# A change to a kernel

A Trainium2 kernel in Tile. Each change is traced through the code before it is run; then its result is given, and at the end why.

## The inputs

From the reference program:

~~~python
D_MODEL = 1024
BATCH = 1
SEQ = 1024
DEPTH = 1
GRID_W = 64
CTX_LEN = 256
NA_HEADS = 8
NA_HEAD_DIM = 64
NA_WIN_H = 8
NA_WIN_W = 16
RET_HEADS = 4
RET_QK_DIM = 128
RET_V_DIM = 256
RET_CHUNK = 128
D_FF = int(math.ceil(8 * D_MODEL / 3 / 128)) * 128
CONV_W = 3
ROPE_BASE = 10000.0
EPS = 1e-6
NA_W = NA_HEADS * NA_HEAD_DIM
RET_QK_W = RET_HEADS * RET_QK_DIM
RET_V_W = RET_HEADS * RET_V_DIM
IN_SPLITS = [NA_W, NA_W, NA_W, RET_QK_W, RET_QK_W, RET_V_W, RET_V_W, D_MODEL, D_MODEL]
IN_COLS = sum(IN_SPLITS)
IN_OFFSETS = [int(o) for o in np.cumsum(IN_SPLITS)[:-1]]
kernel_name = "hybrid_natten_retention_convffn_dit"
_drawn_inputs = setup_inputs
def setup_inputs(seed: int = 0) -> dict:
    key = jax.random.key(seed)
    ks = jax.random.split(key, 20)
    def nrm(k, shape, s):
        return jax.random.normal(k, shape, jnp.float32) * s
    base_decay = jnp.asarray(np.log(1.0 - 2.0 ** (-5.0 - np.arange(RET_HEADS))), jnp.float32)
    return {
        "x": nrm(ks[0], (BATCH, SEQ, D_MODEL), 1.0),
        "c": nrm(ks[1], (BATCH, D_MODEL), 1.0),
        "ctx": nrm(ks[2], (BATCH, CTX_LEN, D_MODEL), 1.0),
        "c_ctx": nrm(ks[3], (D_MODEL,), 1.0),
        "w_ada": nrm(ks[4], (DEPTH, D_MODEL, 6 * D_MODEL), 0.5 * D_MODEL ** -0.5),
        "b_ada": nrm(ks[5], (DEPTH, 6 * D_MODEL), 0.01),
        "norm1_g": 1.0 + nrm(ks[6], (DEPTH, D_MODEL), 0.01),
        "w_in": nrm(ks[7], (DEPTH, D_MODEL, IN_COLS), D_MODEL ** -0.5),
        "na_rpb": nrm(ks[8], (DEPTH, NA_HEADS, 2 * NA_WIN_H - 1, 2 * NA_WIN_W - 1), 0.1),
        "ret_log_decay_fwd": base_decay[None] * (1.0 + nrm(ks[9], (DEPTH, RET_HEADS), 0.05)),
        "ret_log_decay_bwd": base_decay[None] * (1.0 + nrm(ks[10], (DEPTH, RET_HEADS), 0.05)),
        "w_proj_na": nrm(ks[11], (DEPTH, NA_W, D_MODEL), NA_W ** -0.5),
        "w_proj_ret": nrm(ks[12], (DEPTH, RET_V_W, D_MODEL), RET_V_W ** -0.5),
        "w_out": nrm(ks[13], (DEPTH, D_MODEL, D_MODEL), D_MODEL ** -0.5),
        "norm2_g": 1.0 + nrm(ks[14], (DEPTH, D_MODEL), 0.01),
        "w_up": nrm(ks[15], (DEPTH, D_MODEL, 2 * D_FF), D_MODEL ** -0.5),
        "conv_w": nrm(ks[16], (DEPTH, CONV_W, 2 * D_FF), CONV_W ** -0.5),
        "conv_b": nrm(ks[17], (DEPTH, 2 * D_FF), 0.01),
        "w_down": nrm(ks[18], (DEPTH, D_FF, D_MODEL), D_FF ** -0.5),
        "final_norm_g": 1.0 + nrm(ks[19], (D_MODEL,), 0.01),
    }
def setup_inputs(seed=0):
    import zlib
    import numpy as np
    out = dict(_drawn_inputs(seed))
    spreads = {}
    factors = {'b_ada': 5.403,
     'norm1_g': 8.0,
     'na_rpb': 8.0,
     'norm2_g': 8.0,
     'conv_b': 8.0,
     'final_norm_g': 5.673}
    for name, (base, spread) in spreads.items():
        noise = np.random.default_rng([zlib.crc32(name.encode()), seed]).standard_normal(out[name].shape)
        drawn = base * np.exp(spread * noise) if base else spread * noise
        out[name] = __import__('jax').numpy.asarray(drawn.astype(out[name].dtype))
    for name, factor in factors.items():
        out[name] = (out[name] * factor).astype(out[name].dtype)
    return out
~~~

## The kernel

This version passes the check below. Parts that the changes do not touch are left out, as marked.

~~~python
from contextlib import nullcontext
import concourse.bass as bass
import concourse.tile as tile
from concourse import mybir
from concourse._compat import with_exitstack
from concourse.masks import make_identity
F32 = mybir.dt.float32
F32R = mybir.dt.float32r
AF = mybir.ActivationFunctionType
ALU = mybir.AluOpType
AX = mybir.AxisListType
PSUM = bass.MemoryType.PSUM
DRAM = bass.MemoryType.DRAM
P = 128
D = 1024
KB = D // P
T = 1024
# ... lines 18 to 35 left out
def tile_hybrid_layer(ctx, tc: tile.TileContext, io, dbg=None):
    nc = tc.nc
    vec, act, pool, pe, sync = nc.vector, nc.scalar, nc.gpsimd, nc.tensor, nc.sync
    def sb(name, side, bufs=1):
        return tc.alloc_tile_pool(name=name, bufs=bufs, side=side, reuse_waits="tile")
    def ps(name, side, bufs=1):
        return tc.alloc_tile_pool(name=name, bufs=bufs, side=side, space=PSUM, reuse_waits="tile")
    dram = tc.alloc_tile_pool(name="dram", bufs=1, space=DRAM)
# ... lines 44 to 52 left out
    d_gate = dram.tile([2 * KB, 2, P, 512], F32, name="d_gate")
    d_pn = dram.tile([KB, 2, P, 512], F32, name="d_pn")
# ... lines 55 to 76 left out
    wpool = sb("wstream", "left")
    def split(hi, lo, src, lo_eng=None):
        act.copy(hi, src)
        (lo_eng or vec).tensor_tensor(lo, src, hi.bitcast(F32), ALU.subtract)
    def rawload(src, pin=lambda ins: ins):
        raw = wpool.tile([P, 512], F32, tag="raw", bufs=3, name="raw")
        pin(sync.dma_start(raw, src))
        return raw
    def wtile():
        return wpool.tile([P, 2, 512], F32R, tag="wc", bufs=6, name="wc")
    def wload(src, lo_eng=None, into=None):
        raw = rawload(src)
        wc = into if into is not None else wtile()
        split(wc[:, 0], wc[:, 1], raw, lo_eng)
        return wc
# ... lines 92 to 104 left out
        for _ in chain(out, wcs, hi, lo):
# ... lines 106 to 112 left out
    hxpool = sb("hx", "left")
    hcpool = sb("hc", "right")
    hx = [{}, {}]
# ... lines 116 to 130 left out
    def s_tile(tag, bufs, n=D):
# ... lines 132 to 143 left out
    def low(grid, half, kb, dt):
        p, n = (hxpool, 512) if grid else (hcpool, C)
        return p.tile([P, n], dt, tag=f"low{half}{kb}", name="low")
    for kb in (*range(KB // 2, KB), *range(KB // 2)):
        for half in range(2):
            hx[0][kb, half] = hxpool.tile([P, 512], F32R, tag=f"high{half}{kb}", name="hx0")
            xT[True, kb, half] = low(True, half, kb, F32)
    for kb in range(KB):
# ... lines 152 to 158 left out
        for _ in range(n):
            pe.transpose(to, ident, ident)
    def transp(tb, kbs, tags=None, idle=0):
        grid, half, i = tb < NTB, tb // 4 % 2 if tb < NTB else 0, tb % 4 if tb < NTB else tb - NTB
        for n, kb in enumerate(kbs):
# ... lines 164 to 169 left out
    copy = {"act": act.copy, "vec": vec.tensor_copy}
# ... lines 171 to 177 left out
        return x if (grid, half, kb) in moved else tps[grid, half, kb][:, : x.shape[-1]]
# ... lines 179 to 182 left out
        act.activation(h, turned(grid, half, kb), AF.Identity, bias=sh, scale=a)
    def mod_v(grid, half, kb, v=None):
# ... lines 185 to 190 left out
        (hx if grid else hc)[1][kb, half] = lo
# ... lines 192 to 208 left out
    def load_ag(g, q):
        ag[g, q] = s_tile("x", 19)
        sync.dma_start(ag[g, q], io["w_ada1g"][sum(QS[:g]) + q])
# ... lines 212 to 223 left out
    def ag_ev(g, eng):
        arow_s[g] = s0.tile([P, 256], F32, tag="arow", bufs=1, name="arow")
        copy[eng](arow_s[g], arow[g][:, 0:256])
# ... lines 227 to 237 left out
        for kb in GROUPS[g]:
# ... lines 239 to 241 left out
    first = [[wtile() for _ in range(2)] for _ in range(3)]
    cx, ca = {}, {}
    fraw = {}
    def load_f(half, t):
        fraw[half, t] = s_tile("fr", 6, 512)
        sync.dma_start(fraw[half, t], io["w_qkv"][0, t, half])
    def split_hi(half, t):
        act.copy(first[t][half][:, 0], fraw[half, t])
    def split_lo(half, t):
        vec.tensor_tensor(first[t][half][:, 1], fraw[half, t], first[t][half][:, 0].bitcast(F32), ALU.subtract)
    def first_mm(half, kb):
        xh, xl = hxs(0, half)(kb), hxs(1, half)(kb)
        if kb == 0:
            ch[half] = [p_tile(f"c{half}") for _ in range(3)]
# ... lines 256 to 264 left out
    def mm_tile():
        return pmm.tile([P, 512], F32, tag="mm", bufs=2, name="mm")
    gate_list = [(db, br) for db in range(KB) for br in range(2)]
    spilled = {}
    fill = []
    def gate_load():
        g = gate_list[len(fill)]
        fill.append(g)
        return g, [wload(io["w_gate"][g[0], g[1], i]) for i in range(2)]
    def gate_fill(p, tag, bufs, g, wg):
        db, br = g
        for half in range(2):
            m = mm_tile()
            yield from chain(m, wg, hxs(0, half), hxs(1, half), STEP)
            t = p.tile([P, 512], F32, tag=tag, bufs=bufs, name="gs")
            act.copy(t, m)
            act.dma_start(d_gate[db * 2 + br, half], t)
            if half:
                spilled[g] = True
# ... lines 284 to 292 left out
    def load_block(pr, t):
        return [wload(io["w_qkv"][pr, t, i]) for i in range(2)]
# ... lines 295 to 301 left out
    class Pair:
        def __init__(self, pr):
            self.pr = pr
            self.qS = [na.tile([P, T], F32R, tag=f"qS{h}", bufs=2, name=f"qS{h}") for h in range(2)]
            self.kH = [na.tile([P, NK], F32R, tag=f"kH{h}", bufs=2, name=f"kH{h}") for h in range(2)]
            self.kL = kls[pr % 2]
            self.vT = na.tile([P, NK], F32, tag="vT", bufs=1, name="vT")
            self.moved = [0, 0]
        def evac_hi(self, t, half, h, m):
# ... lines 311 to 313 left out
            elif t == 2:
                act.copy(self.vT[:, T:NK] if half == 2 else local(self.vT, half), m[:, :C] if half == 2 else flat8(m))
            elif half < 2:
                act.copy(local(self.kH[h][a], half), flat8(m[a]))
# ... lines 318 to 320 left out
            else:
                act.copy(self.kH[h][a, T:NK], m[a, :C])
# ... lines 323 to 325 left out
        def evac_lo(self, t, half, h, m):
# ... lines 327 to 330 left out
            elif half < 2:
# ... lines 332 to 339 left out
        def proj(self, blocks, t, half):
            m = mm_tile()
# ... lines 342 to 347 left out
        def values(self):
            self.V = na.tile([P, NJ + NCB, 2, 2, HD], F32R, tag="V", bufs=1, name="V")
            for g0, n in ((0, 4), (4, 4), (8, 2)):
# ... lines 351 to 354 left out
                act.copy(hi, tp[:, :n])
                vec.tensor_tensor(self.V[:, g0 : g0 + n, :, 1, :], tp[:, :n], hi.bitcast(F32), ALU.subtract)
        def load_bias(self):
            self.bias = []
            for h in range(2):
                t = na.tile([P, 896], F32, tag="bias", bufs=2, name="bias")
                sync.dma_start(t, io["na_bias"][self.pr * 2 + h])
                self.bias.append(t)
    class Unit:
# ... lines 364 to 370 left out
        def scores(self):
            j, nl, nt, k0, pair = self.j, self.nl, self.nt, self.g0 * P, self.pair
            boff = 0 if j == 0 else (640 if j == NJ - 1 else 256)
            sl = [pna.tile([P, 512], F32, tag="sl", bufs=2, name="sl") for _ in range(2)]
            sc = pna.tile([P, 2, 512], F32, tag="sc", bufs=1, name="sc")[:, :, :C]
            self.st = st = na.tile([P, 16], F32, tag="st", bufs=3, name="st")
            self.Pm = Pm = [na.tile([P, 640], F32, tag="P", bufs=2, name="P") for _ in range(2)]
# ... lines 378 to 393 left out
            vec.reciprocal(rcol[:, pair.pr, :, j], st[:, 12:14])
        def transp(self, part):
            if part == 0:
                self.PT = [na.tile([P, 5, 2, P], F32R, tag="PT", bufs=2, name="PT") for _ in range(2)]
                for h in range(2):
# ... lines 399 to 402 left out
                    act.copy(PT[:, 0:4, 0], tp)
                    vec.tensor_tensor(PT[:, 0:4, 1], tp, PT[:, 0:4, 0].bitcast(F32), ALU.subtract)
            elif self.nch == 5:
# ... lines 406 to 408 left out
                for h in range(2):
                    PT = self.PT[h]
                    act.copy(PT[:, 4, 0], tp[:, h])
                    vec.tensor_tensor(PT[:, 4, 1], tp[:, h], PT[:, 4, 0].bitcast(F32), ALU.subtract)
        def values(self):
# ... lines 414 to 419 left out
            act.copy(rs, R[:, :, P : 2 * P])
            vec.tensor_tensor(rs, R[:, :, 0:P], rs, ALU.add)
        def output(self):
            pr, cs = self.pair.pr, slice(self.j * P, (self.j + 1) * P)
            o = d_ona[pr].rearrange("(h d) q -> d h q", h=2)[:, :, cs]
            if pr * NJ + self.j < NPAIR * NJ - 1:
# ... lines 426 to 429 left out
    def ada_load():
        w = na.tile([P, D], F32, tag="aw", bufs=2, name="aw")
        sync.dma_start(w, io["w_ada2"][len(ada2)])
# ... lines 433 to 437 left out
        late(vec.scalar_tensor_tensor(w, w, 1.0, cs2, ALU.mult, ALU.mult, accum_out=col[:, 16 + i : 17 + i]))
        if i + 2 < 32:
            ada_load()
    KH = KB // 2
# ... lines 442 to 460 left out
    def gate_jobs():
        return weight_jobs(d_g, [io["w_rg"][h] for h in range(RH)] + [io["w_gate"][db] for db in range((NA_FILL + RET_FILL) // 2, KB)])
    def pret_jobs():
        return weight_jobs(d_p, [io["w_pret"].rearrange("(b n) i p x -> n b i p x", b=2)[n] for n in range(KH)])
    def up_jobs():
        return weight_jobs(d_s, [io["w_up"][seq[n]] for n in range(PRE)])
    def down_jobs(j0, j1):
        for j in range(j0, j1):
            b = {(r, c): io["w_down"][c, NH * r + j] for r in range(2) for c in range(2)}
            yield [d_w[j, c] for c in range(4)], b[0, 0], b[0, 1], b[1, 1], b[1, 0]
    def puts(it, src, n):
        late(pool.tensor_copy(tick, src))
        for _ in range(n):
# ... lines 474 to 476 left out
    def load_ex():
        cst["lg"] = const("lg", [P, 2, RH])
        sync.dma_start(ex, io["expo"])
# ... lines 480 to 497 left out
    def next_load(i):
        nraw[i] = rawload(io["w_qkv"][1, 0, i])
    def next_hi(i):
        nxt[i] = place if i else wtile()
        act.copy(nxt[i][:, 0], nraw[i])
    def next_lo(i):
        vec.tensor_tensor(nxt[i][:, 1], nraw[i], nxt[i][:, 0].bitcast(F32), ALU.subtract)
    def next_mm(half, part):
        if part == 0:
            m = mt[1, 0, half] = mm_tile()
# ... lines 508 to 517 left out
    with tc.manual_schedule():
# ... lines 519 to 819 left out
        for shape, dt, tag, bufs in (
            ([P, 896], F32, "bias", 2),
            ([P, 16], F32, "st", 3),
            ([P, 640], F32, "P", 2),
            ([P, NJ + NCB, 2, 2, HD], F32R, "V", 1),
            ([P, 5, 2, P], F32R, "PT", 2),
# ... lines 826 to 880 left out
    def prefetch(pr, t):
        if pr < NPAIR:
            blocks[pr, t] = load_block(pr, t)
        elif len(fill) < NA_FILL:
            gates.append(gate_load())
    def filler():
        for pr in range(1, NPAIR):
            if pr > 1:
                pairs.append(Pair(pr))
            for t in range(3):
                for half in (0, 1, 2) if t else (0, 1) if pr > 1 else ():
                    yield from pairs[pr].proj({t: blocks[pr, t]}, t, half)
                prefetch(pr + 1, t)
        while gates:
            g = gates.pop(0)
# ... lines 896 to 917 left out
        live = i < NPAIR * NJ
# ... lines 919 to 949 left out
    for it in (pieces, hx_sum):
        for _ in it:
# ... lines 952 to 955 left out
    act.copy(rrow[: 2 * NPAIR * NJ, 0], rt_ps[: 2 * NPAIR * NJ, :P])
# ... lines 957 to 964 left out
    sync.dma_start(cosT, io["rope"])
    Dm = rc.tile([P, RH, P], F32, name="Dm")
    def decay_masks():
        dtab = rt.tile([P, 4, P], F32, tag="nrm", bufs=2, name="dtab")
        sync.dma_start(dtab, io["dtab"])
# ... lines 970 to 977 left out
    class Head:
        def __init__(self, h):
# ... lines 980 to 986 left out
            self.wr = {}
            for kb in (4, 5, 0, 1, 6, 7, 2, 3) if h > 1 else self.kbs:
                t = rt.tile([P, 2, 512], F32R, tag="wx", bufs=6, name="wx") if kb >= (KH if h else 6) else None
                self.wr[kb] = wload(io["w_ret"][h, kb], into=t)
# ... lines 991 to 997 left out
        def front(self, i):
            src, tb = (hcp, i) if i < NCB else (hxp, self.order[i - NCB])
            c0 = P if i < NCB else 0
            m = mm_tile()
            for n, kb in enumerate(self.kbs):
                xh, xl = src(0, kb, tb * P, P), src(1, kb, tb * P, P)
                w = self.wr[kb]
# ... lines 1005 to 1009 left out
            act.copy(v[:, 0], m[:, 256:512])
# ... lines 1011 to 1013 left out
            if i < NCB:
                act.copy(r0f[:, 1], m[:, P : 2 * P])
# ... lines 1016 to 1025 left out
        def turn(self, i):
# ... lines 1027 to 1033 left out
            act.copy(qkt[:, 0], tp)
            vec.tensor_tensor(qkt[:, 1], tp, qkt[:, 0].bitcast(F32), ALU.subtract)
        def state(self, i):
# ... lines 1037 to 1039 left out
            need = {NCB: (self.ci,), NCB + NTB - 1: (self.oi,)}.get(i, (0, 1))
# ... lines 1041 to 1061 left out
            if n > 0:
                d = rt.tile([P, DV], F32, tag=f"ds{tb}", bufs=1, name="ds")
                act.copy(d, dS[:, self.oi])
                self.dss[tb] = d
        def mix_a(self, n):
# ... lines 1067 to 1070 left out
            for i, s in ((self.ci, self.sts[tb]), (self.oi, run)):
                act.copy(SS[:, 0, i], s)
# ... lines 1073 to 1083 left out
            split(A[:, 0], A[:, 1], A0[:, 0])
# ... lines 1085 to 1102 left out
        def mix_c(self, n):
# ... lines 1104 to 1109 left out
            act.copy(ot, tp)
# ... lines 1111 to 1125 left out
    def shares():
        for half in range(2):
            for pr in range(NPAIR):
                o, r = (rt.tile([P, 512], F32, tag="nrm", bufs=2, name=n) for n in ("osum", "rrep"))
                part = lambda t: t.rearrange("p (j x) -> p j x", j=NJ)
                late(sync.dma_start(part(o), local(d_ona[pr], half)))
                for h in range(2):
                    late(sync.dma_start(r[h * HD : h * HD + HD], d_r[half, pr, h : h + 1].to_broadcast([HD, 512])))
# ... lines 1134 to 1136 left out
                late(act.copy(hi, perm(o, 8)))
                late(vec.tensor_tensor(lo, perm(o, 8), hi.bitcast(F32), ALU.subtract))
                yield
                for w, t in enumerate((hi, lo)):
                    late(act.dma_start(d_on[w, half, pr].rearrange("p (r j c) -> p r j c", j=NJ, c=8), t.bitcast(F32)))
                yield
    def slot(main, mix, head=None, i=None):
# ... lines 1144 to 1155 left out
        for _ in main:
# ... lines 1157 to 1179 left out
    def tail():
        for _ in range(RET_FILL):
# ... lines 1182 to 1185 left out
    def pieces_of(it, n):
        for _ in range(n):
# ... lines 1188 to 1193 left out
    wpn = {db: [wload(io["w_pna"][db, 0])] for db in (*range(KH, KB), 0, 1)}
    for it in (tl, gate_sums, pret_sums):
        for _ in it:
# ... lines 1197 to 1207 left out
    KH = KB // 2
    def g_ps(name):
        return pg.tile([P, 512], F32, tag="g", bufs=6, name=name)
# ... lines 1211 to 1214 left out
    def hx_sums(k):
        b = {}
        for i, half in ((0, 1), (0, 0), (1, 1), (1, 0)):
# ... lines 1218 to 1225 left out
        for c, src in (("T2", b22), ("T1", b11), ("T3", b12), ("T4", b21)):
            late(act.copy(hxT[c][0][:, k], src))
            late(vec.tensor_tensor(hxT[c][1][:, k], src, hxT[c][0][:, k].bitcast(F32), ALU.subtract))
        yield
    for half in range(2):
        for pr in range(NPAIR):
            for w in range(2):
                sync.dma_start(ona[half][w][:, pr].bitcast(F32), d_on[w, half, pr])
    def open3(out, ah, al, bh, bl, first, last):
        for n, (a, b) in enumerate(((ah, bh), (ah, bl), (al, bh))):
            pe.matmul(out, a, b, start=first and n == 0, stop=last and n == 2, skip_group_check=True)
    class Seven:
        loaded = False
        def load(self):
            self.loaded = True
            self.a21, self.a22, self.a11, self.a12 = [self.raw(self.src[b, i]) for b, i in ((1, 0), (1, 1), (0, 0), (0, 1))]
            self.s1, self.s2, self.s3, self.s4 = (self.raw(None) for _ in range(4))
# ... lines 1243 to 1248 left out
        def weights(self, a):
            w = wtile()
            split(w[:, 0], w[:, 1], a)
            return w
        def prod(self, bank, a, c, first, last):
            w = a if a.shape[1] == 2 else self.weights(a)
            for k, (xh, xl) in enumerate(self.moving(c)):
                open3(bank, w[:, 0, k * P : (k + 1) * P], w[:, 1, k * P : (k + 1) * P], xh, xl, first and k == 0, last and k == KH - 1)
# ... lines 1257 to 1259 left out
        def step(self, n):
            if n == 0:
# ... lines 1262 to 1264 left out
                self.p1, self.u2, self.u3 = (self.tmp() for _ in range(3))
                self.prod(self.X, self.a11, "B11", True, False)
                act.copy(self.p1, self.X)
            elif n == 1:
                self.prod(self.Y, self.s2, "T2", True, False)
                vec.tensor_tensor(self.u2, self.p1, self.Y, ALU.subtract)
            elif n == 2:
                self.prod(self.Z, self.s1, "T1", True, False)
            elif n == 3:
                self.fetch(1, 1)
                self.prod(self.Y, self.s3, "T3", False, False)
                vec.tensor_tensor(self.u3, self.Y, self.p1, ALU.subtract)
                self.add(1, 1, self.u3, self.Z, ALU.subtract)
            elif n == 4:
# ... lines 1279 to 1281 left out
            elif n == 5:
                self.fetch(1, 0)
                self.prod(self.Y, self.a22, "T4", False, True)
                self.add(1, 0, self.Y, self.p1, ALU.subtract)
            else:
                self.fetch(0, 1)
                self.prod(self.Z, self.s4, "B22", False, True)
                self.add(0, 1, self.Z, self.u2, ALU.add)
    HALVES = {"B11": (0, 0), "B21": (KH, 0), "B22": (KH, 1)}
    def interleaved(n0, n):
        return [(i, k) for _, i, k in sorted((7 * i + 2 * k, i, k) for i in range(n0, n) for k in range(7))]
    rows = {}
    class Gates(Seven):
        def __init__(self, kind, n):
            self.kind, self.n = kind, n
            w = io["w_rg" if kind == "ret" else "w_gate"]
            self.src = {(b, i): w[n, b, i] for b in range(2) for i in range(2)}
            self.c = {}
        def load(self):
            n = self.n + (0 if self.kind == "ret" else RH - nsp)
            self.loaded = True
            self.a11, self.s2, self.s1, self.s3, self.a12, self.a22, self.s4 = map(self.raw, (self.src[0, 0], d_g[n, 1], d_g[n, 0], d_g[n, 2], self.src[0, 1], self.src[1, 1], d_g[n, 3]))
        def raw(self, src):
            t = g_raw("wr")
# ... lines 1306 to 1310 left out
        def banks(self):
            self.X, self.Y, self.Z = (g_ps("u") for _ in range(3))
# ... lines 1313 to 1322 left out
        def fetch(self, b, half):
            if self.kind == "ret" or b == 0:
                self.o = gr.tile([P, 512], F32, tag="o", bufs=2, name="o")
                sync.dma_start(self.o, d_oret[2 * self.n + b, :, half * 512 : half * 512 + 512] if self.kind == "ret" else d_pn[self.n, half])
        def done(self, b, half, t=None, src=None):
            t = self.c[b, half]
            src, n, cs = t if src is None else src, self.n, slice(half * 512, half * 512 + 512)
            act.activation(t, src, AF.Silu if self.kind == "ret" else AF.Sigmoid)
            if self.kind == "ret":
                self.rows(b, half, t)
            elif b == 0:
                vec.tensor_tensor(t, t, self.o, ALU.mult)
                pool.dma_start(d_pn[n, half], t)
            else:
                act.dma_start(d_gate[2 * n + 1, half], t)
        def rows(self, b, half, t):
            i, k = self.n // 2, 2 * (self.n % 2) + b
            rows[i, half, k] = r = row_tile("low", k) if half and not i else t
# ... lines 1341 to 1344 left out
            if i == 0 and both:
                rows["T1", k] = t1 = row_tile("high", k)
# ... lines 1347 to 1356 left out
    def row_tile(which, k):
        return hxpool.tile([P, 512], F32, tag=f"{which}1{k}", bufs=1, name="row")
    nsp = len(spilled) // 2
    gu = [Gates("ret", h) for h in range(RH)] + [Gates("merge", db) for db in range(nsp, KB)]
    hs = None
    a2 = cpool.tile([P, KB], F32, name="a2")
    def second_cols():
# ... lines 1364 to 1366 left out
        tpa = g_ps("tpa")
        pe.transpose(tpa[:32, :P], col[:, 16:48], ident)
        arow = ap_.tile([32, P], F32, name="arow")
        act.copy(arow, tpa[:32, :P])
        sync.dma_start(d_ada, arow)
    hs = [hx_sums(k) for k in range(KH)]
    order = [(db, half) for d0 in (KH, 0) for half in range(2) for db in range(d0, d0 + 4)]
    sgt, stores = {}, []
    def sg_load(n):
        db, half = order[n]
        if (db, 0) in spilled:
            sgt[n] = onap.tile([P, 512], F32, tag="pn", bufs=5, name="sgt")
            late(sync.dma_start(sgt[n], d_gate[2 * db, half]))
    for n, (db, half) in enumerate(order):
        if n in (5, 6):
            k = len(wpn) - KH
            raw, wc = rawload(io["w_pna"][k, 0], late), wtile()
            late(act.copy(wc[:, 0], raw))
            late(vec.tensor_tensor(wc[:, 1], raw, wc[:, 0].bitcast(F32), ALU.subtract))
            wpn[k] = [wc]
        for k, at in enumerate(((0, 1, 2), (0, 3, 4), (3, 7, 8), (5, 9, 10))):
            for _ in range(at.count(n)):
# ... lines 1389 to 1391 left out
        m = g_ps("pn")
        mm_a(m, wpn[db], lambda k: ona[half][0][:, k], lambda k: ona[half][1][:, k])
        if n in sgt:
            t = sgt[n]
            late(act.activation(t, t, AF.Sigmoid))
            late(vec.tensor_tensor(t, m, t, ALU.mult))
        else:
            t = onap.tile([P, 512], F32, tag="pn", bufs=5, name="pnt")
            late(act.copy(t, m))
        if n == 8:
            second_cols()
        if stores:
            late(sync.dma_start(*stores.pop()))
        stores.append((d_pn[db, half], t))
    late(sync.dma_start(*stores.pop()))
    gu[0].load()
    ap_.release()
    onap.release()
    gr = sb("gates", "right")
    PRET = (("A11", "B11"), ("S2", "T2"), ("A12", "B21"), ("S3", "T3"), ("A22", "T4"), ("S1", "T1"), ("S4", "B22"))
    xraw, xop, wraw, wop_ = {}, {}, {}, {}
    def x_load(p, k, tile):
        c = PRET[p][1]
        if c == "T2":
            xraw[p, k] = rows["T1", k]
        elif c == "T3":
            xraw[p, k] = rows[0, 1, k]
        else:
            xraw[p, k] = t = tile()
# ... lines 1421 to 1427 stand in the diff
        a = PRET[p][0]
        if a[0] == "A":
# ... lines 1430 to 1436 stand in the diff
    steps = interleaved(0, len(gu))
    last = len(gu) - 1
    marks = {steps.index((last, k)): k for k in range(7)}
    for n, (i, k) in enumerate(steps):
        gu[i].step(k)
        if k in (1, 2, 3):
            puts(up_sums, (gu[i].u3 if k == 3 else gu[i].u2)[:, 0:1], 1)
        if n in marks:
            m = marks[n]
            if m < 4:
                x_load(0, m, lambda: g_raw("xr"))
            if 0 < m < 5:
                x_split(0, m - 1)
            if m in (4, 5):
                w_load(0, m - 4)
            if m > 4:
                w_split(0, m - 5)
            if m == 6:
                for c in range(KH):
                    x_load(1, c, None)
                    x_split(1, c)
    gr.release()
    tg.release()
    rr.release()
    onp.release()
    gpool = [sb(f"gates{i}", "right") for i in range(2)]
# ... lines 1463 to 1542 stand in the diff
    h2p = sb("h2", "left")
    h2 = [[h2p.tile([P, 2, 512], F32R, tag="h2", bufs=KB, name="h2a") for _ in range(KB)], None]
# ... lines 1545 to 1553 stand in the diff
        xr = op.tile([P, D], F32, tag="xn", bufs=2, name="xn")
        sync.dma_start(x1, io["x"][tb * P : (tb + 1) * P])
        for dh in range(2):
            cs = slice(dh * 512, dh * 512 + 512)
            m = po.tile([P, 512], F32, tag="o", bufs=2, name="om")
            for kb in range(KB):
                wc = wo[kb, dh]
                h_, l_ = mg[kb, half]
                mm3(m, h_[:, ts], l_[:, ts], wc[:, 0], wc[:, 1], kb == 0, kb == KB - 1)
            vec.tensor_tensor(xr[:, cs], m, gate1[:, cs], ALU.mult)
            vec.tensor_tensor(x1[:, cs], xr[:, cs], x1[:, cs], ALU.add)
        sync.dma_start(d_x1[tb * P : (tb + 1) * P], x1)
        ss = op.tile([P, 2], F32, tag="ss", bufs=2, name="ss")
        act.activation(xr, x1, AF.Square, accum_out=ss[:, 0:1])
        vec.tensor_scalar(ss[:, 0:1], ss[:, 0:1], 1.0 / D, EPS, ALU.mult, ALU.add)
        pool.tensor_tensor(ss[:, 1:2], ss[:, 0:1], mhalf[:, 0:1], ALU.pow)
        vec.tensor_scalar(xr, x1, ss[:, 1:2], None, ALU.mult)
        return xr
    vos = {}
    def norm_out(tb, xr):
        half, ts = tb // 4, slice((tb % 4) * P, (tb % 4 + 1) * P)
        if tb == 4:
            h2[1] = {kb: (gtile(0, F32R, "h2h"), gtile(0, F32R, "h2l")) for kb in range(KH, KB)}
            for b in range(4):
                vos[b] = [gtile(0, F32, "vo").rearrange("p (k t) -> p k t", t=P) for _ in range(2)]
                for i, t in enumerate(vos[b]):
                    sync.dma_start(t, d_h[b, :, i * KH : (i + 1) * KH])
        vr = op.tile([P, KB, P], F32, tag="v", bufs=2, name="v")
        for kg in range(2):
            tp = po.tile([P, 4, P], F32, tag="t", bufs=2, name="tp2")
            for k in range(4):
                pe.transpose(tp[:, k], xr[:, (kg * 4 + k) * P : (kg * 4 + k + 1) * P], ident)
# ... lines 1586 to 1608 left out
        k0, half = HALVES[c]
# ... lines 1610 to 1613 left out
    class Opening:
        def __init__(self, n):
            self.n, self.whole, self.u = n, n < 2, None
            w = io["w_up"][seq[n], 0]
            self.src = (w[0], w[1], d_s[n, 3])
            self.raw, self.w = {}, {}
        def load(self, load, *ks):
            for k in ks:
                self.raw[k] = load(self.src[k])
        def split(self, k, into=None):
            w = wtile() if into is None else None
            self.w[k] = w = (w[:, 0], w[:, 1]) if into is None else [gtile(0, F32R, into) for _ in range(2)]
            split(*w, self.raw[k])
        def prod(self, k):
            c = ("B11", "B21", "B22")[k]
            if k == 0:
                self.X, self.p1 = u_bank(0 if self.n < 3 else 1), gtile(0, F32, "pu")
            elif k == 2:
                self.Z = u_bank(self.n)
            w, bank = self.w[k], self.Z if k == 2 else self.X
            for i, (xh, xl) in enumerate(h2_blocks(c)):
                open3(bank, w[0][:, i * P : (i + 1) * P], w[1][:, i * P : (i + 1) * P], xh, xl, k != 1 and i == 0, k != 0 and i == KH - 1)
        def keep_p(self):
            act.copy(self.p1, self.X)
        def keep_z(self):
            self.z = rp.tile([P, 512], F32, tag="r", bufs=12, name="zs")
            act.copy(self.z, self.Z)
        def keep(self, u=None):
            self.u = u
            self.c = u[:, 0:512] if u is not None else rp.tile([P, 512], F32, tag="r", bufs=12, name="cs")
            act.copy(self.c, self.X)
    A11, A12, A22, S1, S2, S3, S4 = range(7)
    class Stream:
        def __init__(self, srcs, ahead):
            self.srcs, self.ahead, self.tiles, self.n = srcs, ahead, {}, 0
        def get(self, src):
            n = self.n
            assert self.srcs[n] == src
            for i in range(n, min(n + self.ahead + 1, len(self.srcs))):
                if i not in self.tiles:
                    self.tiles[i] = ur_load(down_source(*self.srcs[i]))
            self.n += 1
            return self.tiles[n]
    def conv(j, gate, value):
        at = tap.tile([P, T], F32, tag="act", bufs=3, name="at")
# ... lines 1659 to 1681 left out
    class Up(Seven):
        def __init__(self, n, j):
            self.n, self.j = n, j
            self.src = {(b, i): io["w_up"][j, b, i] for b in range(2) for i in range(2)}
# ... lines 1686 to 1691 left out
        def raw(self, src):
            return ur_load(src) if src is not None else rp.tile([P, 512], F32, tag="r", bufs=12, name="s")
        def tmp(self):
            return gtile(0, F32, "pu")
        def banks(self):
            self.X, self.Y, self.Z = (u_bank(self.n) for _ in range(3))
            self.u = [uu_tile() for _ in range(2)]
# ... lines 1699 to 1705 left out
        def c11(self):
            act.copy(self.dst(0, 0), self.X)
# ... lines 1708 to 1710 left out
    class Later(Up):
        def __init__(self, o):
            super().__init__(o.n, seq[o.n])
            self.o, self.p1 = o, o.p1
        def load(self):
            self.s2, self.s1 = ur_load(d_s[self.n, 1]), ur_load(d_s[self.n, 0])
        def step(self, m):
            n = (1, 2, 3, 5, 6)[m]
            if n == 1:
# ... lines 1720 to 1725 left out
                self.u2, self.u3 = self.tmp(), self.tmp()
# ... lines 1727 to 1729 left out
            if n == 3:
                self.u = [self.o.u or uu_tile(), uu_tile()]
                if self.o.u is None:
                    act.copy(self.dst(0, 0), self.o.c)
            super().step(n)
            if self.o.whole and n == 1:
                pool.tensor_tensor(self.o.z, self.o.z, self.u2, ALU.add)
            elif self.o.whole and n == 3:
                vec.tensor_tensor(self.dst(0, 1), self.Z, self.o.z, ALU.add)
            elif self.o.whole and n == 5:
                self.done(0, 1)
    DOWN = (("A11", "B11"), ("S2", "T2"), ("A12", "B21"), ("S3", "T3"), ("S1", "T1"), ("A22", "T4"), ("S4", "B22"))
    def down_source(j, c):
        x, n = c[0], int(c[1:])
        if x == "T":
            return d_w[j, n - 1]
        if x == "B":
            return io["w_down"][n % 10 - 1, NH * (n // 10 - 1) + j]
        return d_a[{"A11": A11, "A12": A12, "A22": A22, "S1": S1, "S2": S2, "S3": S3, "S4": S4}[c], j]
    opening = [Opening(n) for n in range(EARLY)]
    o0, o1, o2, o3 = opening
    xr = None
    for tb in range(NTB):
        if tb == NTB - 1:
            o0.load(rawload, 0, 1)
            o0.split(0)
            o0.split(1)
            o1.load(rawload, 0)
            o1.split(0, "wu")
            o1.load(rawload, 1)
            o1.split(1, "wu")
# ... lines 1761 to 1769 stand in the diff
    for _ in up_sums:
        pass
    with tc.manual_schedule():
        o0.prod(0)
        o0.keep_p()
        o1.prod(0)
        o1.keep_p()
        ts, vr = slice(3 * P, 4 * P), [gtile(0, F32, "vr").rearrange("p (k t) -> p k t", t=P) for _ in range(2)]
        tps7 = [po.tile([P, 4, P], F32, tag="t", bufs=2, name="tp2") for _ in range(2)]
        o0.prod(1)
        for kg in (1, 0):
            for k in range(4):
                pe.transpose(tps7[kg][:, k], xr[:, (4 * kg + k) * P : (4 * kg + k + 1) * P], ident)
        o1.prod(1)
        op.release()
        wop.release()
        gpool[1].release()
        rp = sb("raws", "right")
        tpl = sb("combs", "right")
        tap = sb("conv", "right")
        def ur_load(src):
            t = rp.tile([P, 512], F32, tag="r", bufs=12, name="ur")
            sync.dma_start(t, src)
            return t
        def uu_tile():
            return tap.tile([P, T], F32, tag="uu", bufs=4, name="uu")
        combs = {c: [tpl.tile([P, 4, KH, P], F32R, name=f"T{c}{i}") for i in range(2)] for c in (1, 0, 2, 3)}
# ... lines 1797 to 1800 left out
        def comb(c, *bs):
            t = combs[c]
            for b in bs:
                split(t[0][:, b], t[1][:, b], craw[c, b].rearrange("p (k t) -> p k t", k=KH))
# ... lines 1805 to 1811 left out
        o2.split(0)
        o0.split(2)
        (b11, b21), (b12, b22) = vos[3], vr
        t2, t3 = (gtile(0, F32, "vt").rearrange("p (k t) -> p k t", t=P) for _ in range(2))
        for kb in (*range(KH, KB), *range(KH)):
# ... lines 1817 to 1821 left out
        for kb in range(KH, KB):
            act.copy(h2[1][kb][0][:, ts], vr[1][:, kb % KH])
        vec.tensor_tensor(b11, b11, b12, ALU.subtract)
        vec.tensor_tensor(t2, b22, b11, ALU.add)
        for kb in range(KH, KB):
            vec.tensor_tensor(h2[1][kb][1][:, ts], vr[1][:, kb % KH], h2[1][kb][0][:, ts].bitcast(F32), ALU.subtract)
        o2.split(1)
# ... lines 1829 to 1840 left out
        o3.split(0)
        o1.split(2)
        comb(1, 0, 1, 2)
        o3.split(1)
# ... lines 1845 to 1870 left out
    sync.dma_start(cw, io["conv_w"])
    cb = tap.tile([P, 2 * NF], F32, name="cb")
    sync.dma_start(cb, io["conv_b"])
    units = [u0 if n == 0 else Later(opening[n]) if n < EARLY else Up(n, j) for n, j in enumerate(seq)]
    dn_sums = block_sums(down_jobs(0, NH))
    order, at = [], 0
# ... lines 1877 to 1880 left out
    for _, i, n in sorted(order):
        if i or n > 1:
            units[i].step(n)
        if n in (1, 3) and i >= EARLY - 1:
            puts(dn_sums, (units[i].u2 if n == 1 else units[i].u3)[:, 0:1], 2)
            act_sum(1)
    for _ in dn_sums:
# ... lines 1888 to 1896 left out
    sync.dma_start(fg, io["final_g"].to_broadcast([P, D]))
    gate2 = brow(3, dp.tile([P, D], F32, name="gate2"))
    ssf = dp.tile([P, NTB, 6], F32, name="ssf")
    QB = NTB // 2
# ... lines 1901 to 1903 left out
    def operands(p, j):
        a, w = h2p.tile([P, 2, 512], F32R, tag="h2", bufs=KB, name="ahl"), wtile()
        for t, c in zip((a, w), DOWN[p]):
            src = stream.get((j, c))
# ... lines 1908 to 1910 left out
            else:
                split(t[:, 0], t[:, 1], src)
        return a, w
    def rows_of(tb, dh):
        t = dw_tile("xr", 4)
        sync.dma_start(t, d_x1[tb * P : (tb + 1) * P, dh * 512 : dh * 512 + 512])
        return t
    def gs(dh):
        return slice(dh * 512, dh * 512 + 512)
    banks = [[pd[g].tile([P, 512], F32, tag="y", bufs=4, name="y") for _ in range(QB)] for g in range(2)]
    def steps(p, js, first, last):
        g = p % 2
        for j in js:
            a, w = operands(p, j)
            for b in range(QB):
                ts = slice(b * P, (b + 1) * P)
                open3(banks[g][b], a[:, 0, ts], a[:, 1, ts], w[:, 0], w[:, 1], first and j == 0, last and j == NH - 1)
    part = {}
    def square(tb, dh, junk):
        act.activation(junk, part[tb, dh], AF.Square, accum_out=ssf[:, tb, dh : dh + 1])
    def early_part(tb, dh):
        s, z = ssf[:, tb], part[tb, dh]
        pool.tensor_scalar(s[:, 2:3], s[:, dh : dh + 1], 1.0 / D, EPS, ALU.mult, ALU.add)
        pool.tensor_tensor(z, z, fg[:, gs(dh)], ALU.mult)
# ... lines 1935 to 1938 left out
    def scaled(tb, dh):
        s, ts = ssf[:, tb], slice(tb * P, (tb + 1) * P)
        z0, z1 = part[tb, 1 - dh], part[tb, dh]
        act.activation(z0, z0, AF.Copy, scale=s[:, 4:5])
        vec.scalar_tensor_tensor(z1, z1, s[:, 4:5], fg[:, gs(dh)], ALU.mult, ALU.mult)
        (act if tb == QB - 1 else sync).dma_start(io["out"][ts, gs(1 - dh)], z0)
        sync.dma_start(io["out"][ts, gs(dh)], z1)
    def finish(tb, dh):
        factor(tb, dh)
        scaled(tb, dh)
    stream = Stream([(j, c) for p in DOWN for j in range(NH) for c in p], 8)
    p1, u2, u3 = ([gtile(0, F32, "pd") for _ in range(QB)] for _ in range(3))
    steps(0, range(NH), True, False)
    for b in range(QB):
        act.copy(p1[b], banks[0][b])
    steps(1, range(NH), True, True)
    for b in range(QB):
        vec.tensor_tensor(u2[b], banks[1][b], p1[b], ALU.subtract)
# ... lines 1957 to 1965 left out
    for b in range(QB):
        vec.tensor_tensor(u3[b], u2[b], banks[1][b], ALU.subtract)
    for b in range(QB):
        pool.tensor_tensor(p1[b], u2[b], gate2[:, gs(1)], ALU.mult)
        pool.tensor_tensor(p1[b], p1[b], rows_of(b, 1), ALU.add)
    steps(4, range(NH), True, False)
    for b in range(QB):
        x, z = rows_of(QB + b, 1), dw_tile("x2", NTB)
        part[QB + b, 1] = z
        vec.tensor_tensor(z, banks[0][b], u3[b], ALU.subtract)
# ... lines 1976 to 1980 left out
    for b in range(QB):
        tb = QB + b
        x, z = rows_of(tb, 0), dw_tile("z", 6)
        part[tb, 0] = z
        vec.tensor_tensor(z, u2[b], banks[1][b], ALU.subtract)
# ... lines 1986 to 1991 left out
    with tc.manual_schedule():
        tl = [operands(6, j) for j in range(NH - NL, NH)]
        for b in range(QB):
            ts = slice(b * P, (b + 1) * P)
            z, junk = dw_tile("z", 6), dw_tile("xr", 4)
# ... lines 1997 to 1999 left out
            for c in parts:
                for i, (a, w) in enumerate(tl):
                    open3(banks[0][b][:, c], a[:, 0, ts], a[:, 1, ts], w[:, 0, c], w[:, 1, c], False, i == NL - 1)
# ... lines 2003 to 2007 left out
            for n, c in enumerate(parts):
                vec.tensor_tensor(z[:, c], banks[0][b][:, c], gate2[:, 512 + c.start : 512 + c.stop], ALU.mult)
                vec.tensor_tensor(z[:, c], p1[b][:, c], z[:, c], ALU.subtract)
# ... lines 2011 to 2017 left out
            elif b:
# ... lines 2019 to 2027 left out
    wpool.release()
# ... lines 2029 to 2031 left out
def layout(inputs):
# ... lines 2033 to 2068 left out
    out["w_out"] = ac(g["w_out"][0].reshape(KB, P, 2, 512).transpose(2, 0, 1, 3))
# ... lines 2070 to 2105 left out
def build(nc, arrays):
    io = {k: nc.dram_tensor(f"in_{k}", a.shape, mybir.dt.from_np(a.dtype), kind="ExternalInput").ap() for k, a in arrays.items()}
    io["out"] = nc.dram_tensor("out_0_dram", (T, D), F32, kind="ExternalOutput").ap()
    with tile.TileContext(nc) as tc:
        tile_hybrid_layer(tc, io)
# ... lines 2111 to 2118 left out
~~~

## The check

Each version is built for the chip and then run in the instruction-level simulator with its race detector on. The run must end, and the outputs must be finite and agree with the reference within bounds. A version can fail by a data race, a semaphore race, a deadlock, NaN or inf, wrong values, a read of memory that it has not written, or a refusal by the build. The simulator fills memory that was never written with NaN and refuses most reads of bytes that still belong to an earlier tile. Tile gives a tile its slot at its first write; tiles of one tag take their slots in the order in which the code first writes them, while other ready work may be reordered; a deadlock over slots is found when the kernel is built.

## Change 1, to the kernel above

~~~diff
--- before.py
+++ after.py
@@ -1421,7 +1421,7 @@
             i, half = HALVES.get(c, (0, 0))
             sync.dma_start(t, d_rt[int(c[1] == "4"), k] if c[0] == "T" else d_orr[i + k, :, half * 512 : half * 512 + 512])
     def x_split(p, k):
-        r, i = ((0, 0), (0, KH), (1, KH))[p % 3]
+        r, i = ((0, 0), (0, KH), (1, KH))[(0, 1, 2, 0, 1, 2, 1)[p]]
         xop[p, k] = [hxpool.tile([P, 512], F32R, tag=f"{t}{r}{i + k}", bufs=1, name="xop") for t in ("high", "low")]
         split(*xop[p, k], xraw.pop((p, k)))
     def w_load(p, n):
@@ -1430,7 +1430,11 @@
             src = io["w_pret"][n + KH * (int(a[1]) - 1), int(a[2]) - 1]
         else:
             src = d_p[n, {"1": 0, "2": 1, "3": 2, "4": 3}[a[1]]]
-        wraw[p, n] = rawload(src)
+        if p == 0 or n % 2:
+            wraw[p, n] = rawload(src)
+        else:
+            wraw[p, n] = gtile(1, F32, "wr")
+            sync.dma_start(wraw[p, n], src)
     def w_split(p, n):
         wop_[p, n] = wc = wtile()
         split(wc[:, 0], wc[:, 1], wraw.pop((p, n)))
@@ -1463,80 +1467,116 @@
     def gtile(half, dt, name):
         return gpool[half].tile([P, 512], dt, tag="g", bufs=2 * KB + 1, name=name)
     sg = {}
-    def merge_load(db, half):
-        sg[db, 0, half] = gtile(half, F32, "sg")
-        sync.dma_start(sg[db, 0, half], d_pn[db, half])
-        sg[db, 1, half] = t = gtile(half, F32, "sg")
-        sync.dma_start(t, d_gate[2 * db + 1, half])
-        if (db, 1) in spilled:
-            act.activation(t, t, AF.Sigmoid)
     wop = sb("wout", "right")
     gate1 = wop.tile([P, D], F32, name="gate1")
     def brow(i, t):
         sync.dma_start(t, d_ada[8 * i : 8 * i + 8].rearrange("a b -> (a b)").unsqueeze(0).to_broadcast([P, D]))
         return t
+    def merge_load(db, half):
+        sg[db, half] = t = [gtile(half, F32, "sg") for _ in range(2)]
+        sync.dma_start(t[0], d_pn[db, half])
+        sync.dma_start(t[1], d_gate[2 * db + 1, half])
+    def merge_gate(db, half):
+        t = sg[db, half][1]
+        if (db, 1) in spilled:
+            act.activation(t, t, AF.Sigmoid)
+    def merged(db, half, src):
+        s_, g = sg[db, half]
+        vec.tensor_tensor(g, src, g, ALU.mult)
+        pool.tensor_tensor(g, g, s_, ALU.add)
     mg = {}
-    def merged(db, half, src):
-        g = sg[db, 1, half]
-        vec.tensor_tensor(g, src, g, ALU.mult)
     def merge(db, half):
-        g, s_ = sg[db, 1, half], sg[db, 0, half]
-        pool.tensor_tensor(g, g, s_, ALU.add)
+        g = sg[db, half][1]
         mg[db, half] = h_, l_ = gtile(half, F32R, "mh"), gtile(half, F32R, "ml")
         split(h_, l_, g)
-    def p_banks(g):
-        return [g_ps("pr") if g == 0 or n > 1 else mm_tile() for n in range(KH)]
-    wo = {}
-    def wo_load(kb):
-        t = wop.tile([P, 2, 512], F32R, tag="wo", bufs=KB, name="wo")
-        wo[kb, 0] = wload(io["w_out"][0, kb], into=t)
-    pb = [p_banks(0), None]
-    p1, u2, u3 = {}, {}, {}
-    for p in range(7):
-        if p == 1:
-            pb[1] = p_banks(1)
-            brow(0, gate1)
-        g = (0, 1, 0, 1, 1, 0, 0)[p]
-        for n in range(KH):
-            q = KH * p + n
-            if p < 5:
-                x_load(p + 2, n, lambda: gtile(1, F32, "xr"))
-            if q + 2 < 7 * KH:
-                w_load(*divmod(q + 2, KH))
-            if p < 2:
-                wo_load(q)
-            if p in (1, 3, 4, 5):
-                merge_load(*{1: (n, 0), 3: (n + KH, 0), 4: (n + KH, 1), 5: (n, 1)}[p])
-            bank = pb[g][n]
-            w = wop_[p, n]
-            for k in range(KH):
-                open3(bank, w[:, 0, k * P : (k + 1) * P], w[:, 1, k * P : (k + 1) * P], *xop[p, k], p in (0, 1, 5) and k == 0, p in (2, 4, 6) and k == KH - 1)
-            if p == 0:
-                p1[n] = gtile(1, F32, "p1")
-                act.copy(p1[n], bank)
-            elif p == 1:
-                u2[n] = row_tile("high", n)
-                vec.tensor_tensor(u2[n], p1[n], bank, ALU.subtract)
-            elif p == 2:
-                merged(n, 0, bank)
-                merge(n, 0)
-            elif p == 3:
-                u3[n] = row_tile("low", n)
-                vec.tensor_tensor(u3[n], bank, p1[n], ALU.subtract)
-            elif p == 4:
-                vec.tensor_tensor(p1[n], bank, p1[n], ALU.subtract)
-                merged(n + KH, 0, p1[n])
-                merge(n + KH, 0)
-            elif p == 5:
-                vec.tensor_tensor(u3[n], u3[n], bank, ALU.subtract)
-                merged(n + KH, 1, u3[n])
-            else:
-                vec.tensor_tensor(u2[n], u2[n], bank, ALU.add)
-                merged(n, 1, u2[n])
-            if p < 5:
-                x_split(p + 2, n)
-            if q + 2 < 7 * KH:
+    wo, woraw = {}, {}
+    def wo_load(kb, dh=0):
+        woraw[kb, dh] = raw = gtile(1, F32, "wr") if dh == 0 else wpool.tile([P, 512], F32, tag="raw", bufs=3, name="raw")
+        sync.dma_start(raw, io["w_out"][dh, kb])
+    def wo_split(kb, dh=0):
+        if dh == 0:
+            wo[kb, dh] = t = wop.tile([P, 2, 512], F32R, tag="wo", bufs=KB, name="wo")
+        else:
+            wo[kb, dh] = t = wop.tile([P, 2, 512], F32R, tag="wx", bufs=2, name="wx") if kb >= 6 else wtile()
+        split(t[:, 0], t[:, 1], woraw.pop((kb, dh)))
+    def p_bank(g, n):
+        return g_ps("pr") if g == 0 or n > 1 else mm_tile()
+    pb, p1, u2, u3 = {}, {}, {}, {}
+    GROUP = (0, 1, 0, 1, 1, 0, 0)
+    AHEAD = {0: 2, 1: 3, 2: 4, 3: 5, 5: 6}
+    WO = {1: (0, 1), 2: (2, 3), 3: (4, 5), 4: (6,), 5: (7,)}
+    WX = {24: (6,), 25: (7,), 26: (0, 1), 27: (2, 3)}
+    NQ = 7 * KH
+    def loads(q):
+        p, n = divmod(q, KH)
+        if p in AHEAD:
+            x_load(AHEAD[p], n, lambda: gtile(1, F32, "xr"))
+        if q + 2 < NQ:
+            w_load(*divmod(q + 2, KH))
+        for kb in WO.get(q, ()):
+            wo_load(kb)
+        for kb in WX.get(q, ()):
+            wo_load(kb, 1)
+    def product(q):
+        p, n = divmod(q, KH)
+        if p < 2:
+            pb[p, n] = p_bank(p, n)
+        bank, w = pb[GROUP[p], n], wop_[p, n]
+        for k in range(KH):
+            open3(bank, w[:, 0, k * P : (k + 1) * P], w[:, 1, k * P : (k + 1) * P], *xop[p, k], p in (0, 1, 5) and k == 0, p in (2, 4, 6) and k == KH - 1)
+    def evacuated(q):
+        p, n = divmod(q, KH)
+        bank = pb[GROUP[p], n]
+        if p == 0:
+            p1[n] = row_tile("high", n)
+            act.copy(p1[n], bank)
+        elif p == 1:
+            u2[n] = gtile(1, F32, "u2")
+            vec.tensor_tensor(u2[n], p1[n], bank, ALU.subtract)
+        elif p == 2:
+            merged(n, 0, bank)
+        elif p == 3:
+            u3[n] = row_tile("low", n)
+            vec.tensor_tensor(u3[n], bank, p1[n], ALU.subtract)
+        elif p == 4:
+            vec.tensor_tensor(p1[n], bank, p1[n], ALU.subtract)
+            merged(n + KH, 0, p1[n])
+        elif p == 5:
+            vec.tensor_tensor(u3[n], u3[n], bank, ALU.subtract)
+            merged(n + KH, 1, u3[n])
+        else:
+            vec.tensor_tensor(u2[n], u2[n], bank, ALU.add)
+            merged(n, 1, u2[n])
+    with tc.manual_schedule():
+        for q in (0, 1):
+            loads(q)
+        for q in range(NQ + 1):
+            p, n = divmod(q, KH)
+            if q + 2 < NQ:
+                loads(q + 2)
+            for q0, b, half in ((5, 0, 0), (13, KH, 0), (17, KH, 1), (22, 0, 1)):
+                if 0 <= q - q0 < KH:
+                    merge_load(b + q - q0, half)
+            if q == 10:
+                brow(0, gate1)
+            if q < NQ:
+                product(q)
+            if q:
+                evacuated(q - 1)
+            if q + 2 < NQ:
                 w_split(*divmod(q + 2, KH))
+            if p in AHEAD:
+                x_split(AHEAD[p], n)
+            for kb in WO.get(q, ()):
+                wo_split(kb)
+            for kb in WX.get(q, ()):
+                wo_split(kb, 1)
+            for q0, half in ((8, 0), (24, 1)):
+                if 0 <= q - q0 < KH:
+                    merge_gate(q - q0, half)
+            for q0, b in ((10, 0), (18, KH)):
+                if 0 <= q - q0 < KH:
+                    merge(b + q - q0, 0)
     hxpool.release()
     pg.release()
     pmm.release()
@@ -1545,9 +1585,10 @@
     op = sb("outp", "right")
     po = ps("out_ps", "left")
     pu = [ps("u_ps0", "right")]
-    for kb in (6, 7, 0, 1, 2, 3, 4, 5):
-        t = (wop if kb >= 6 else op).tile([P, 2, 512], F32R, tag="wx", bufs=2, name="wx") if kb >= 4 else None
-        wo[kb, 1] = wload(io["w_out"][1, kb], into=t)
+    for kb in (4, 5):
+        wo[kb, 1] = wload(io["w_out"][1, kb], into=op.tile([P, 2, 512], F32R, tag="wx", bufs=2, name="wx"))
+    for kb in range(KB):
+        merge(kb, 1)
     def out_proj(tb):
         half, ts = tb // 4, slice((tb % 4) * P, (tb % 4 + 1) * P)
         x1 = op.tile([P, D], F32, tag="x1", bufs=3, name="x1")
@@ -1761,9 +1802,6 @@
         nx = out_proj(tb)
         if tb < NTB - 2:
             puts(up_sums, nx[:, 0:1], 3)
-        if tb < KH:
-            merge(KH + tb, 1)
-            merge(tb, 1)
         if tb:
             norm_out(tb - 1, xr)
         xr = nx
~~~

### Trace

1. The hunks, in the diff's order.
 - `x_split`: operand set 6 moves from tags `high0k/low0k` (k in 0..3) to `high0{4+k}/low0{4+k}`.
 - `w_load`: for p > 0 and even n, the raw block sits in `gtile(1)`, otherwise in `raw` (3 slots).
 - `merge_load`, `merge_gate`, `merged`, `merge`: `sg` is rekeyed as a pair, and the sigmoid and the pool add move.
 - `wo_load/wo_split`: loads and splits are separated; dh=0 goes through `gtile(1)`, dh=1 through `raw`.
 - Main loop: rewritten under `tc.manual_schedule()`, with loads two trips ahead and evacuation one trip behind. `p1` moves to `high1n`, `u2` to `gtile(1)`.
 - After the loop: only `wo` 4 and 5 of dh=1 are loaded, and `merge(kb, 1)` runs for all kb. The merges inside the `tb` loop go.

2. Does `w_load` reach `gtile` before `gpool` exists? The calls before the loop are `w_load(0, m - 4)`, with p = 0, so they take `rawload`. `loads(0)` and `loads(1)` bring (0,2) and (0,3), again `rawload`. The first `gtile` use is index 4, in trip 0. This closes.

3. Operand sets. `x_split(2,n)` runs in trips 0..3 (set 2), `x_split(3,n)` in trips 4..7 (set 0; products 0..3 are written before), `x_split(4,n)` in trips 8..11 (set 1; last reader product 7), `x_split(5,n)` in trips 12..15 (set 2; last reader product 11), and `x_split(6,n)` in trips 20..23 (set 1; readers of `xop[4]` are products 16..19). Each product needs all four k: product 12 needs set 3, complete at trip 7; product 20 needs set 5, complete at 15; product 24 needs set 6, complete at 23. With the old entry, set 6 would have gone to set 0, which is also free; both are sound.

4. Row tiles. `p1[n]` takes `high1n` in trip n+1. The earlier tile there, `rows["T1", n]`, is read by `x_split(1, c)` before the loop. `u3[n]` takes `low1n` in trip 13+n, and `rows[0, 1, n]` is read by `x_split(3,n)` in trip 4+n. The last read of `u3[n]` is `evacuated(20+n)`, before `hxpool.release()`. `u2` now lives in `gpool[1]`. No name is read before it is written.

5. PSUM. `pb[0,n]` are four `g` banks; `pb[1,n]` are two `mm` and two `g` tiles. That gives g = 6 and mm = 2, the stated bufs. Group 0: product n opens, `evacuated(n)` copies in trip n+1, product 8+n adds and stops, `evacuated(8+n)` reads in trip 9+n, product 20+n opens again, `evacuated(20+n)` reads, product 24+n adds. Group 1: product 4+n opens, trip 5+n reads, product 12+n adds, trip 13+n reads, product 16+n stops, trip 17+n reads. The tile dependencies order each read against the next write. Each start opens a whole bank that has only one group, so the Trainium skill's PSUM page, where the first matmul clears its bank and quadrants, is satisfied. A product and the evacuation behind it touch different banks.

6. Algebra. The formulas for `p1`, `u2`, `u3` and the four `merged` targets equal the removed ones. `merged` now does the multiply and the pool add together; `merge` then only splits. The pool add has SBUF operands only, as GpSimd requires.

7. Sigmoid timing. `merge_gate(n,0)` is in trip 8+n, its load in trip 5+n, and `evacuated(8+n)` in trip 9+n. `merge_gate(n,1)` is in trip 24+n, its load in 22+n, its use in 25+n. For db 4..7 there is no gate call now. It would matter only if a spilled (db,1) had db ≥ 4. `NA_FILL` and `RET_FILL`, which decide that, are on left-out lines, so no fault is shown.

8. Splits of the merged halves. `merge(n,0)` is in trip 10+n, after `merged` in 9+n; `merge(4+n,0)` is in 18+n, after 17+n. The last is `evacuated(27)` in trip 28, and `merge(3,1)` follows the loop. `out_proj` finds all of `mg`.

9. `gtile(1)`, 17 slots, in program order. Before the loop: x20, x21, wo0, wo1 = 4. Trip 1 after its loads: 10. Trip 3 end: 5. Trip 8 peak: 9. Trip 16 end: u2 (4) and w20 = 5. Trip 17: two merge tiles, 7. Trip 18 end: 10. Trip 19: 13. Trip 20 after its loads: u2 4, w22 and w24 2, x60..x62 3, `sg` 8 = 17, exactly full. Trip 20 end 15; trip 21 peak 16; trip 22: w26 and two `sg` give 17 before the evacuation frees one; trips 23..25 peak at 16. After trip 28: eight `g` tiles. Merge k (from 0) then needs 10+k, at most 17. It fits.

10. `gtile(0)`. Loads in trips 5..8 give 8; by trip 13 end 8 split tiles and 2 = 10; trip 16: 16. Trip 17 frees one; trip 18 frees one and its merge adds two before freeing one: peak 16. It ends at 16, under 17.

11. `raw`, 3 slots. Odd w blocks are loaded four trips ahead and split two ahead, so two are live. Trip 22 adds wo6. Trip 23: w25, wo6, w27 fill all three, and wo7 is a fourth first write, with `w_split` of 25 written later in that same trip. Does this lock? On the sync queue wo7 waits for w25's split. That split needs w25's load, issued in trip 21, and a `wc` slot. ACT and DVE work before it needs products up to 23 and `sg[6,1]`, loaded in trip 19. Nothing there is behind wo7.

12. The same for the rest. wo0 takes wo6's slot (split in trip 24), wo1 w27's or wo7's (trip 25), wo2 the other, wo3 wo0's (trip 26). Behind wo1 on sync stands `merge_load(2,1)`, needed from trip 26; behind wo3 stands `merge_load(3,1)`, needed by `merge_gate` in trip 27, after wo0's split in trip 26. w27's load precedes all of them and product 27 needs only its trip 25 split. No cycle forms, if each engine keeps its own order and may run past a blocked queue. Whether the manual block wants the slot free at the program point is not printed; this remains a risk.

13. `wc`, 6 slots: by trip 27, w27 and wo0..wo3 make five, and w27 is read by product 27. Tag `wx` in `wop` holds 6 and 7, two slots; 4 and 5 use `op`. The later `o0` splits bring `wc` to six.

14. `brow(0, gate1)` in trip 10 precedes every read of `gate1` in `out_proj`. `wop` tags and counts are the same as before; `wx` tiles are only written earlier.

15. The riskiest new access is the chain of `raw` loads in trips 23..25 ahead of their releases. It is closed by `w_split(*divmod(q + 2, KH))` and `wo_split(kb, 1)`, which depend on nothing behind the blocked loads. The exact fill of `gtile(1)` at trip 20 is closed by its count of 17. Forecast: it passes, with a slot deadlock as the main alternative.

Verdict before the run: it passes the check (chance of passing: 75 in 100).

### Result

The version passed the check.

## Why change 1 passed

A near version deadlocked:

~~~text
DeadlockException: Deadlock detected!
Tile xop_10677 (needed by I-10679, InstTensorCopy from kernel.py::79) is waiting for a slot of tag 'high00' of pool 'hx' (bufs=1); all of that tag's slots are held by xop_10441.
If the tiles on a line above must be live at the same time, raise bufs= for their tag or give some of them another tag.
  line 2154, in kernel: build(nc, arrays)
  line 2147, in build: with tile.TileContext(nc) as tc:
~~~

From that version to this one:

~~~diff
--- before.py
+++ after.py
@@ -1422,5 +1422,5 @@
             sync.dma_start(t, d_rt[int(c[1] == "4"), k] if c[0] == "T" else d_orr[i + k, :, half * 512 : half * 512 + 512])
     def x_split(p, k):
-        r, i = ((0, 0), (0, KH), (1, KH))[(0, 1, 2, 0, 1, 0, 2)[p]]
+        r, i = ((0, 0), (0, KH), (1, KH))[(0, 1, 2, 0, 1, 2, 1)[p]]
         xop[p, k] = [hxpool.tile([P, 512], F32R, tag=f"{t}{r}{i + k}", bufs=1, name="xop") for t in ("high", "low")]
         split(*xop[p, k], xraw.pop((p, k)))
~~~

The operand sets share one slot per tag, so they could most easily break where a set is rewritten while products still read it. `AHEAD` puts `x_split(5, n)` in trips 12 to 15. Every product of p = 3 (12 to 15) reads all four `xop[3, k]`, because `product` loops over k.

The passing table `(0, 1, 2, 0, 1, 2, 1)` sends set 5 to entry 2, `(1, KH)`. Its earlier tiles, `xop[2, k]`, are last read by product 11. Set 6 goes to entry 1, last read by product 19, and is written in trips 20 to 23.

The near version's entry for set 5 is 0, the place of set 3. In trip 12 the `act.copy` of `x_split(5, 0)` then needs `high00`, likely held by `xop[3, 0]` (the message names only xop_10441). That tile is free only after product 15. Product 15 needs `w_split` of index 15, whose own `act.copy` comes in trip 13, behind the blocked copy. The cycle closes.

The message states the rule: tag `high00` of pool `hx` has bufs=1 and all its slots are held. That version's set 6 in entry 2 was free as well, so the entry for set 5 is what decides.

On a chip. No chip run of this version is shown, and a pass in the simulator leaves that open.

The trace in hindsight. Step 3 decided it: it tested each rewritten set against its last reading product.

False steps:
- Step 9, "Trip 3 end: 5": three tiles are live (w6, wo6, wo7). The peak of 17 stands.
- Step 10, "under 17": in trip 21 the last half-0 merge adds two tiles to 15, so `gtile(0)` reaches 17 of 17.
- Step 11, "needs products up to 23": the last evacuation before that split is `evacuated(22)`, so product 22.

The build settles the doubt of step 12: a first write ahead of the release in program order is accepted in the manual block when, as for wo7, the release depends on nothing behind that write. Step 7 rested on the left-out `NA_FILL` and `RET_FILL`; the pass fits its reading.

To carry over. When operand sets rotate through single-slot tags in a manually ordered loop, check for each rewrite that the old set's last reading product, and the splits that product needs, come earlier in program order.
